# A change to a kernel

A Trainium2 kernel in Tile. Each change is traced through the code before it is run; then its result is given, and at the end why.

## The inputs

From the reference program:

~~~python
D_MODEL = 2048
BATCH = 1
SEQ = 256
DEPTH = 2
HEAD_DIM = 128
ROPE_THETA = 500000.0
ROPE_DIM = HEAD_DIM // 4
N_MEM = 256
X_HEADS = 4
MOBA_HEADS = 8
MOBA_BLOCK = 256
MOBA_TOPK = 3
MOBA_QCHUNK = 32
NSA_HEADS = 8
NSA_GROUPS = 2
NSA_CMP_LEN = 32
NSA_CMP_STRIDE = 16
NSA_SEL_LEN = 64
NSA_TOPK = 16
NSA_WINDOW = 512
NSA_QCHUNK = 64
WIN_QBLOCK = 128
RET_HEADS = 8
RET_DK = 256
RET_DV = 512
RET_CHUNK = 128
RET_THETA = 10000.0
D_FF = 5632
CONV_WIDTH = 3
N_EVEN = (DEPTH + 1) // 2
N_ODD = DEPTH // 2
RMS_EPS = 1e-6
NEG = -1e30
FORCE = 1e9
AB_SIZES = (MOBA_HEADS * HEAD_DIM,) * 3 + (NSA_HEADS * HEAD_DIM,) + (NSA_GROUPS * HEAD_DIM,) * 6 + (NSA_HEADS * 3,)
AB_COLS = sum(AB_SIZES)
C_SIZES = (RET_HEADS * RET_DK,) * 2 + (RET_HEADS * RET_DV,) * 2
C_COLS = sum(C_SIZES)
kernel_name = 'hybrid_moba_nsa_retention_convffn'
~~~

The reference program's inputs, by name, type and shape:

~~~text
x: float32 [1, 256, 2048]
mem: float32 [1, 256, 2048]
positions: int32 [1, 256]
norm_mix: float32 [2, 2048]
norm_cross: float32 [2, 2048]
norm_ffn: float32 [2, 2048]
norm_mem: float32 [2048]
norm_final: float32 [2048]
w_in_ab: float32 [1, 2048, 5656]
cmp_pe_k: float32 [1, 32, 128]
cmp_w1_k: float32 [1, 4096, 128]
cmp_w2_k: float32 [1, 128, 128]
cmp_pe_v: float32 [1, 32, 128]
cmp_w1_v: float32 [1, 4096, 128]
cmp_w2_v: float32 [1, 128, 128]
w_out_ab: float32 [1, 2048, 2048]
w_in_c: float32 [1, 2048, 12288]
ret_gn: float32 [1, 8, 512]
w_out_c: float32 [1, 4096, 2048]
w_q_x: float32 [2, 2048, 512]
w_kv_x: float32 [2, 2048, 1024]
w_o_x: float32 [2, 512, 2048]
w_up: float32 [2, 2048, 11264]
conv_w: float32 [2, 3, 11264]
conv_b: float32 [2, 11264]
w_down: float32 [2, 5632, 2048]
~~~

## The kernel

This version passes the check below.

~~~python
from contextlib import ExitStack
from collections import deque
from itertools import chain
import numpy as np
import concourse.bass as bass
import concourse.tile as tile
from concourse import mybir
from concourse._compat import with_exitstack
from concourse.masks import make_identity
F32 = mybir.dt.float32
F32R = mybir.dt.float32r
BF16 = mybir.dt.bfloat16
I32 = mybir.dt.int32
AF = mybir.ActivationFunctionType
ALU = mybir.AluOpType
AX = mybir.AxisListType
P = 128
S = 256
D = 2048
ND = D // P
EPS = 1e-6
NEG = -1e30
D_FF = 5632
NFF = D_FF // P
RET_HEADS = 8
FFN_CHUNKS = (6, 6, 8, 8, 8, 8)
MAGIC = 12582912.0
PAR, PAR_END = {}, 0
for _name, _n in (("mix", 32), ("cross", 32), ("mem", 16), ("ffn", 32), ("gn", 32), ("pe_k", 32),
                  ("pe_v", 32), ("conv0", 352), ("conv1", 352)):
    PAR[_name] = (PAR_END, PAR_END + _n)
    PAR_END += _n
def cols(c0, c1, n):
    return [(c, n) for c in range(c0, c1, n)]
WIDTHS = {
    "w_in_ab": cols(0, 2048, 256) + cols(2048, 3072, 512) + cols(3072, 5376, 256) + [(5376, 280)],
    "w_in_c": cols(0, 4096, 256) + cols(4096, 8192, 512) + cols(8192, 12288, 256),
    "w_up": cols(0, 2 * D_FF, 256),
    "w_q_x": cols(0, 512, 256),
    "w_kv_x": cols(0, 512, 256) + [(512, 512)],
    "w_out_ab": cols(0, D, 512),
    "w_out_c": cols(0, D, 512),
    "w_o_x": cols(0, D, 512),
    "w_down": cols(0, D, 512),
}
PI_IN = 3.1415925
def pieces(value, n, bits, top):
    out, rest, q = [], float(value), float(top)
    for _ in range(n):
        p = np.floor(rest / q) * q
        out.append(float(p))
        rest -= p
        q /= 2.0**bits
    out.append(float(np.float32(rest)))
    return out
@with_exitstack
def hybrid_kernel(ctx: ExitStack, tc: tile.TileContext, a, out):
    nc = tc.nc
    pe, act, dve, pool = nc.tensor, nc.scalar, nc.vector, nc.gpsimd
    sb = ctx.enter_context(tc.tile_pool(name="sb", bufs=1))
    ps = ctx.enter_context(tc.tile_pool(name="ps", bufs=1, space=bass.MemoryType.PSUM))
    count = [0]
    def new(shape, dt=F32, tag=None, bufs=1):
        count[0] += 1
        name = f"t{count[0]}"
        return sb.tile(shape, dt, name=name, tag=tag or name, bufs=bufs)
    def work(shape=(P, S), tag="w", bufs=12):
        return new(list(shape), F32, tag, bufs)
    def long():
        return new([P, 512], F32, "long", 9)
    def small(n):
        return new([P, n], F32, "small", 12)
    def acc_tile():
        count[0] += 1
        return ps.tile([P, 2, 512], F32, name=f"acc{count[0]}", tag="acc", bufs=2)
    def bank():
        count[0] += 1
        return ps.tile([P, 512], F32, name=f"bank{count[0]}", tag="bank", bufs=4)
    def slab_tile():
        return new([P, 2 * S], F32R, "xs", 32)
    ident = new([P, P])
    make_identity(nc, ident)
    ones = new([P, P])
    pool.memset(ones, 1.0)
    eps = new([P, 1])
    pool.memset(eps, EPS)
    ident_bf = new([P, P], BF16)
    def raw_tile():
        return new([P, 1024], F32, "raw", 4)
    par = new([P, PAR_END])
    def load_par(eng, *names):
        c0, c1 = PAR[names[0]][0], PAR[names[-1]][1]
        eng.dma_start(par[:, c0:c1], a["par"][:, c0:c1])
    def gain(name):
        return par[:, PAR[name][0] : PAR[name][1]]
    conv = [gain(f"conv{l}").rearrange("p (i j) -> p i j", i=4) for l in range(2)]
    def slabs4(name, i, dst, eng):
        eng.dma_start(dst, a[name][:, i * 4 * S : (i + 1) * 4 * S].rearrange("p (s t) -> p s t", t=S))
    class Norm:
        def __init__(self):
            self.sq = new([P, 8], F32, "sq", 2)
        def add(self, t, g):
            junk = new([P, 512], F32, "p", 7)
            act.activation(junk, part(t, g), AF.Square, accum_out=self.sq[:, 4 * t + g : 4 * t + g + 1])
        def column(self):
            v = small(2)
            dve.tensor_reduce(v, self.sq.rearrange("p (t i) -> p t i", t=2), axis=AX.X, op=ALU.add)
            self.c = rsqrt_of(v, D)
            return self.c
        def row_steps(self):
            self.r = new([P, S], F32, "rstd", 2)
            self.column()
            yield
            yield
            act.activation(self.r, on_rows(self.c), AF.Copy)
    def rsqrt_col(sums, n):
        b = bank()
        for t in range(2):
            pe.matmul(b[:, t : t + 1], sums[:, t * P : (t + 1) * P], ones[:, 0:1], start=True, stop=True)
        return rsqrt_of(b[:, 0:2], n)
    def rsqrt_of(sums, n, r=None):
        v = small(2)
        dve.tensor_scalar(v, sums, 1.0 / n, EPS, op0=ALU.mult, op1=ALU.add)
        i = new([P, 2], I32, "smalli", 4)
        dve.tensor_scalar(i, v.bitcast(I32), 1, None, op0=ALU.logical_shift_right)
        r = r.bitcast(I32) if r is not None else new([P, 2], I32, "rcol", 4)
        dve.tensor_scalar(r, i, -1.0, 1597463007.0, op0=ALU.mult, op1=ALU.add)
        r = r.bitcast(F32)
        dve.tensor_scalar_mul(v, v, -0.5)
        for _ in range(3):
            q = small(2)
            dve.tensor_mul(q, r, r)
            dve.tensor_mul(q, q, v)
            dve.scalar_tensor_tensor(r, q, 1.5, r, op0=ALU.add, op1=ALU.mult)
        return r
    def on_rows(col):
        b = bank()
        for t in range(2):
            pe.matmul(b[:, t * P : (t + 1) * P], col[:, t : t + 1].to_broadcast([P, P]), ident, start=True, stop=True)
        return b[:, 0:S]
    def xhat_hi(x, h, gcol):
        act.activation(x[:, 0:S], h, AF.Copy, scale=gcol)
    def xhat_lo(x, h, gcol):
        dve.scalar_tensor_tensor(x[:, S:], h, gcol, x[:, 0:S].bitcast(F32), op0=ALU.mult, op1=ALU.subtract)
    def xhat(h, gcol):
        x = slab_tile()
        xhat_hi(x, h, gcol)
        xhat_lo(x, h, gcol)
        return x
    def split(src):
        x = slab_tile()
        act.activation(x[:, 0:S], src, AF.Copy)
        dve.tensor_sub(x[:, S:], src, x[:, 0:S].bitcast(F32))
        return x
    class Weight:
        def __init__(self, name, k, layer=0):
            self.flat, self.k = a[name][layer], k
        def part(self, s, m, c0, ncol):
            o = self.k * c0 + s * P * ncol
            return self.flat[o : o + P * m * ncol].rearrange("(p f) -> p f", p=P)
    def weights(w, s0, ns, c0, ncol):
        per = 1024 // ncol
        for r0 in range(0, ns, per):
            m = min(per, ns - r0)
            raw, hi, lo = raw_tile(), new([P, 1024], F32R, "whi", 4), new([P, 1024], F32R, "wlo", 4)
            nc.sync.dma_start(raw[:, 0 : m * ncol], w.part(s0 + r0, m, c0, ncol))
            act.activation(hi[:, 0 : m * ncol], raw[:, 0 : m * ncol], AF.Copy)
            dve.tensor_sub(lo[:, 0 : m * ncol], raw[:, 0 : m * ncol], hi[:, 0 : m * ncol].bitcast(F32))
            for i in range(m):
                yield hi[:, i * ncol : (i + 1) * ncol], lo[:, i * ncol : (i + 1) * ncol]
    def product_b(w, xs, c0, evac, s0=0, n=2):
        run(product_b_steps(weights(w, s0, len(xs), c0, 2 * P), xs, evac), n=n)
    side = deque()
    def pump(n=2):
        for g in [side[i] for i in range(min(n, len(side)))]:
            if next(g, run) is run:
                side.remove(g)
    def run(*gens, n=2):
        gens = list(gens)
        while gens:
            for g in list(gens):
                if next(g, run) is run:
                    gens.remove(g)
                pump(n)
    def product_b_steps(ws, xs, evac, step=4, n=None, turn=True):
        acc = acc_tile()
        n = n or len(xs)
        for i, k0 in enumerate(range(0, n, step)):
            ks = range(k0, min(k0 + step, n))
            parts = [next(ws) for _ in ks]
            last = ks[-1] == n - 1
            kj = [(k, j) for k in ks for j in range(2)]
            jk = [(k, j) for j in range(2) for k in ks]
            def upper(order, end):
                for k, j in order:
                    pe.matmul(acc[:, j, :], parts[k - k0][0][:, j * P : (j + 1) * P], xs[k], start=(k == 0),
                              stop=(end and k == n - 1))
            def lower(order, end):
                for k, j in order:
                    pe.matmul(acc[:, j, 0:S], parts[k - k0][1][:, j * P : (j + 1) * P], xs[k][:, 0:S], start=False,
                              stop=(end and k == n - 1))
            if turn and i % 2:
                lower(kj, False)
                upper(jk if last else kj, last)
            else:
                upper(kj, False)
                lower(jk if last else kj, last)
            if not last:
                yield
        for j in range(2):
            evac(j, acc[:, j, :])
    def product_a(w, xs, c0, ncol, evac, n=2):
        run(product_a_steps(w, xs, c0, ncol, evac), n=n)
    def product_a_steps(w, xs, c0, ncol, evac, s0=0, ws=None, n=None):
        n = n or len(xs)
        ws = ws or weights(w, s0, n, c0, ncol)
        acc = acc_tile()
        for k in range(n):
            hi, lo = next(ws)
            for t in range(2):
                o = acc[:, t, 0:ncol]
                xh = xs[k][:, t * P : (t + 1) * P]
                xl = xs[k][:, S + t * P : S + (t + 1) * P]
                pe.matmul(o, xh, hi, start=(k == 0), stop=False)
                pe.matmul(o, xh, lo, start=False, stop=False)
                pe.matmul(o, xl, hi, start=False, stop=(k == n - 1))
            if (k + 1) % max(1, 1024 // ncol) == 0 and k < n - 1:
                yield
        for t in range(2):
            evac(t, acc[:, t, 0:ncol])
    def halves(acc):
        t = work()
        act.activation(t, acc[:, S:], AF.Copy)
        u = work()
        dve.tensor_add(u, acc[:, 0:S], t)
        return u
    def into(dst, acc, row):
        dve.tensor_mul(dst, halves(acc), row)
    res = [new([P, D]) for _ in range(2)]
    def part(t, g):
        return res[t][:, 512 * g : 512 * g + 512]
    def feed(norm, xs, gains):
        def turn(g):
            yield
            yield
            for s in range(4 * g, 4 * g + 4):
                b = bank()
                for t in range(2):
                    pe.transpose(b[:, t * P : (t + 1) * P], res[t][:, s * P : (s + 1) * P], ident)
                xs[s] = xhat(b[:, 0:S], gains[:, s : s + 1])
        def f(g):
            for t in range(2):
                norm.add(t, g)
            side.append(turn(g))
        return f
    w_ab = Weight("w_in_ab", D)
    xs_mix = []
    x_in = [long().rearrange("p (s t) -> p s t", t=S) for _ in range(ND // 2)]
    held = [[], []]
    ready = [deque(), deque()]
    first = [product_b_steps(iter(ready[i].popleft, None), xs_mix, lambda j, acc, i=i: held[i].append(halves(acc)), n=ND, turn=False)
             for i in range(2)]
    sums = None
    def load_x(h):
        nc.sync.dma_start(x_in[h].rearrange("p s t -> p (s t)"), a["x"][:, 2 * h * S : (2 * h + 2) * S])
    act.activation(new([P, 1]), eps, AF.Copy, scale=eps)
    engines = {mybir.EngineType.Activation, mybir.EngineType.DVE, mybir.EngineType.PE}
    with tc.manual_schedule(engines=engines):
        load_par(nc.sync, "mix")
        first_raw = raw_tile()
        for h in range(2):
            load_x(h)
            nc.sync.dma_start(first_raw[:, 512 * h : 512 * h + 512], w_ab.part(0, 4, 4096, 256)[:, 512 * h : 512 * h + 512])
        for i in range(5):
            if i < 4:
                raws = [first_raw if i == 0 else raw_tile(), raw_tile()]
                his = [new([P, 1024], F32R, "whi", 4) for _ in range(2)]
                los = [new([P, 1024], F32R, "wlo", 4) for _ in range(2)]
                for q in range(2):
                    if i or q:
                        nc.sync.dma_start(raws[q], w_ab.part(4 * i, 4, 4096 + 256 * q, 256))
                for h in {0: (2, 3), 1: (4, 5, 6, 7)}.get(i, ()):
                    load_x(h)
                for k in range(4):
                    s = 4 * i + k
                    xs_mix.append(slab_tile())
                    g = gain("mix")[:, s : s + 1]
                    xhat_hi(xs_mix[s], x_in[s // 2][:, s % 2, :], g)
                    c = slice(k * 256, k * 256 + 256)
                    if i == 0:
                        dve.tensor_copy(his[0][:, c], raws[0][:, c])
                    xhat_lo(xs_mix[s], x_in[s // 2][:, s % 2, :], g)
                for q in range(2):
                    if i or q:
                        act.activation(his[q], raws[q], AF.Copy)
                    dve.tensor_sub(los[q], raws[q], his[q].bitcast(F32))
                    ready[q].extend((his[q][:, c : c + 256], los[q][:, c : c + 256]) for c in range(0, 1024, 256))
            if i > 0:
                for g in first:
                    next(g, None)
            if i < 4:
                for h in range(2):
                    x2 = x_in[2 * i + h].rearrange("p s t -> p (s t)")
                    if sums is None:
                        sums = long()
                        act.activation(sums, x2, AF.Square)
                    else:
                        sq = long()
                        act.activation(sq, x2, AF.Square)
                        dve.tensor_add(sums, sums, sq)
    col = new([P, 2])
    row = new([P, S], F32, "rstd", 2)
    kcv = [long().rearrange("p (g n) -> p g n", g=2) for _ in range(2)]
    tri = new([P, P], BF16)
    cmask = new([P, 2, 16])
    def setup_steps():
        load_par(pool, "cross", "pe_v")
        tri_f = work((P, P))
        pool.dma_start(tri_f, a["c_tri"])
        dve.tensor_copy(tri, tri_f)
        dve.tensor_copy(ident_bf, ident)
        pool.dma_start(cmask, a["c_cmask"])
        yield
        load_par(pool, "conv0", "conv1")
        for t in range(2):
            nc.sync.dma_start(res[t], a["rows"][t * P : (t + 1) * P, :])
    sin_l, cos_l = {}, {}
    def angle_steps(l):
        posi = new([P, S], I32, "w", 12)
        pool.dma_start(posi, a["positions"][0].partition_broadcast(P))
        yield
        yield
        x, y, k = work(), work(), work()
        dve.tensor_copy(k, posi)
        dve.tensor_scalar_mul(x, k, cst[:, 1 - l : 2 - l])
        for period, parts in ((two_pi * 4096, pieces(two_pi * 4096, 6, 7, 256.0)),
                              (two_pi, pieces(two_pi, 4, 7, 2.0**-4))):
            dve.tensor_scalar(k, x, 1.0 / period, MAGIC, op0=ALU.mult, op1=ALU.add)
            dve.tensor_scalar(k, k, MAGIC, None, op0=ALU.subtract)
            for i, c in enumerate(parts):
                dve.scalar_tensor_tensor(x, k, -c, x, op0=ALU.mult, op1=ALU.add)
                if i % 3 == 2:
                    yield
        dve.tensor_scalar(y, x, np.pi / 2, -two_pi, op0=ALU.is_gt, op1=ALU.mult)
        dve.scalar_tensor_tensor(y, x, np.pi / 2, y, op0=ALU.add, op1=ALU.add)
        for src, dst in ((x, sin_l), (y, cos_l)):
            dve.tensor_scalar(src, src, PI_IN, -PI_IN, op0=ALU.min, op1=ALU.max)
            dst[l] = new([P, S]) if l else new([P, S], F32, "k", 12)
            act.activation(dst[l], src, AF.Sin)
    two_pi = 2.0 * np.pi
    cst = new([P, 4])
    pool.dma_start(cst, a["c_cols"])
    def softmax(s, spans, scale=1.0, gate=None):
        p = new([P, 512], F32, "p", 7)
        nm, sm, r = small(2), small(2), small(2)
        for t, (c0, c1) in enumerate(spans):
            dve.tensor_reduce(nm[:, t : t + 1], s[:, c0:c1], axis=AX.X, op=ALU.max, negate=True)
        if scale != 1.0:
            dve.tensor_scalar_mul(nm, nm, scale)
        for t, (c0, c1) in enumerate(spans):
            act.activation(p[:, c0:c1], s[:, c0:c1], AF.Exp, bias=nm[:, t : t + 1], scale=scale,
                           accum_out=sm[:, t : t + 1])
        dve.reciprocal(r, sm)
        if gate is not None:
            dve.tensor_mul(r, r, gate)
        for t, (c0, c1) in enumerate(spans):
            dve.tensor_scalar_mul(p[:, c0:c1], p[:, c0:c1], r[:, t : t + 1])
        return p
    def transposed(p, blocks, width):
        b = bank()
        for i, (t, kb) in enumerate(blocks):
            c = t * width + kb * P
            pe.transpose(b[:, i * P : (i + 1) * P], p[:, c : c + P], ident)
        n = len(blocks) * P
        pt = new([P, 512], F32, "p", 7)
        act.activation(pt[:, 0:n], b[:, 0:n], AF.Copy)
        return pt
    CAUSAL = ((0, P), (P, 3 * P))
    def causal(q, k, gate=None):
        s = bank()
        pe.matmul(s[:, 0:P], q[:, 0:P], k[:, 0:P], start=True, stop=False)
        pe.matmul(s[:, 0:P], ident_bf, tri, start=False, stop=True)
        pe.matmul(s[:, P : 3 * P], q[:, P:], k, start=True, stop=False)
        pe.matmul(s[:, 2 * P : 3 * P], ident_bf, tri, start=False, stop=True)
        return softmax(s, CAUSAL, 1.0, gate)
    def causal_t(p):
        return transposed(p, [(0, 0), (0, 1), (0, 2)], 0)
    def pv(o, v, pt, c0, first=True, last=True):
        pe.matmul(o[:, 0:S], v[0][:, c0 : c0 + P], pt[:, 0:S], start=first, stop=False)
        pe.matmul(o[:, P:S], v[1][:, c0 : c0 + P], pt[:, S : 3 * P], start=False, stop=last)
    mem_rms = []
    def mem_part(i):
        m = raw_tile()
        nc.sync.dma_start(m, a["mem"][:, 4 * i * S : (4 * i + 4) * S])
        return m
    def mem_rms_steps():
        total = new([P, S])
        for i in range(4):
            m = mem_part(i)
            act.activation(m, m, AF.Square)
            dve.tensor_add(m[:, 0:512], m[:, 0:512], m[:, 512:])
            if i == 0:
                dve.tensor_add(total, m[:, 0:S], m[:, S : 2 * S])
            else:
                dve.tensor_add(m[:, 0:S], m[:, 0:S], m[:, S : 2 * S])
                dve.tensor_add(total, total, m[:, 0:S])
            yield
            yield
        c = new([P, 2])
        b = bank()
        for t in range(2):
            pe.matmul(b[:, t : t + 1], total[:, t * P : (t + 1) * P], ones[:, 0:1], start=True, stop=True)
        rsqrt_of(b[:, 0:2], D, c)
        yield
        yield
        act.activation(total, on_rows(c), AF.Copy)
        mem_rms.extend((total, c))
    def cross(l, xs, norm, head_done):
        scale = P**-0.5
        qt, kt = [], []
        def ev_q(j, acc):
            q = new([P, S], F32, "k", 12)
            into(q, acc, norm.r)
            qt.append(q)
        xm = []
        w_q, w_kv, w_o = Weight("w_q_x", D, l), Weight("w_kv_x", D, l), Weight("w_o_x", 512, l)
        def mem_steps():
            for i in range(4):
                m = mem_part(i)
                for s in range(4):
                    xm.append(xhat(m[:, s * S : (s + 1) * S], gain("mem")[:, 4 * i + s : 4 * i + s + 1]))
                yield
        side.extend((norm.row_steps(), mem_steps()))
        run(*[product_b_steps(weights(w_q, 0, ND, 2 * P * blk, 2 * P), xs, ev_q) for blk in range(2)], n=4)
        def ev_k(j, acc):
            k = new([P, S], F32, "k", 12)
            into(k, acc, mem_rms[0])
            kt.append(k)
        os, vs = [None] * 4, []
        def head(h):
            yield
            s = bank()
            for t in range(2):
                pe.matmul(s[:, t * S : (t + 1) * S], qt[h][:, t * P : (t + 1) * P], kt[h], start=True, stop=True)
            p = softmax(s, ((0, S), (S, 2 * S)), scale)
            yield
            yield
            yield
            pt = transposed(p, [(t, kb) for kb in range(2) for t in range(2)], S)
            while not vs:
                yield
            o = bank()
            for kb in range(2):
                pe.matmul(o[:, 0:S], vs[kb][:, h * P : (h + 1) * P], pt[:, kb * S : (kb + 1) * S], start=(kb == 0), stop=(kb == 1))
            os[h] = split(o[:, 0:S])
        for blk in range(2):
            product_b(w_kv, xm, blk * 2 * P, ev_k, n=4)
            side.extend(head(2 * blk + i) for i in range(2))
        v = [long(), long()]
        product_a(w_kv, xm, 512, 512, lambda t, acc: act.activation(v[t], acc, AF.Copy, scale=mem_rms[1][:, t : t + 1]),
                  n=4)
        vs.extend(v)
        while side:
            pump(4)
        out_product(w_o, os, 0, head_done)
    def residual(g, done=None):
        def ev(t, acc):
            dve.tensor_add(part(t, g), part(t, g), acc)
            if t and done is not None:
                done(g)
        return ev
    def out_product(w, xs, s0, done=None):
        for g in range(4):
            run(product_a_steps(w, xs, 512 * g, 512, residual(g, done), s0=s0))
    def mixer_ab(xs, row, col, kcv):
        w = w_ab
        scale = P**-0.5
        cos_k, cos_q, row_q = new([P, S], F32, "tabs", 3), new([P, S], F32, "tabs", 3), new([P, S], F32, "tabs", 3)
        sin_k = new([32, S])
        def start_steps():
            b = bank()
            for t in range(2):
                for h in range(2):
                    c = h * S + t * P
                    pe.matmul(b[:, t : t + 1], sums[:, c : c + P], ones[:, 0:1], start=(h == 0), stop=(h == 1))
            rsqrt_of(b[:, 0:2], D, col)
            yield
            yield
            act.activation(row, on_rows(col), AF.Copy)
            for i in range(2):
                for j in range(2):
                    dve.tensor_mul(kcv[i][:, j, :], held[i][j], row)
            yield from angle_steps(0)
            dve.tensor_copy(cos_k, row)
            dve.tensor_mul(cos_k[0:32, :], row[0:32, :], cos_l[0][0:32, :])
            dve.tensor_scalar_mul(cos_q, cos_k, scale)
            dve.tensor_scalar_mul(row_q, row, scale)
            dve.scalar_tensor_tensor(sin_k, sin_l[0][0:32, :], cst[0:32, 2:3], row[0:32, :], op0=ALU.mult, op1=ALU.mult)
        swap = [(i + 16) % 32 for i in range(32)]
        def rotated(dst, u, isq):
            m = work()
            dve.stream_shuffle(m[0:32, :], u[0:32, :], swap)
            dve.tensor_mul(dst, u, cos_q if isq else cos_k)
            dve.scalar_tensor_tensor(m[0:32, :], m[0:32, :], scale if isq else 1.0, sin_k, op0=ALU.mult, op1=ALU.mult)
            dve.tensor_add(dst[0:32, :], dst[0:32, :], m[0:32, :])
        def block(c0, ev):
            product_b(w, xs, c0, ev)
        def compress(i, kind, t, done):
            w1 = a["cmp_w1_" + kind][0].rearrange("(l d) j -> d l j", d=P)
            rs = []
            for f in range(8):
                r = new([P, 512], F32, "xs", 32).rearrange("p (l j) -> p l j", j=P)
                nc.sync.dma_start(r, w1[:, 4 * f : 4 * f + 4, :])
                rs.append(r)
            for _ in range(4):
                yield
            v = t.rearrange("p g (n l) -> p l g n", l=16)
            es = []
            for f in range(2):
                pe_t = gain("pe_" + kind)[:, 16 * f : 16 * f + 16]
                e = long()[:, 0:480].rearrange("p (l g n) -> p l g n", l=16, g=2)
                for g in range(2):
                    dve.tensor_add(e[:, :, g, :], v[:, :, g, f : f + 15], pe_t.unsqueeze(2).to_broadcast([P, 16, 15]))
                es.append(e)
            hp = bank()
            w2 = new([P, P], F32, "cmp_w2", 1)
            nc.sync.dma_start(w2, a["cmp_w2_" + kind][0])
            for f in range(4):
                yield
                for li in range(8):
                    ll = 8 * f + li
                    pe.matmul(hp[:, 0:30], rs[ll // 4][:, ll % 4, :], es[f // 2][:, ll % 16].rearrange("p g n -> p (g n)"),
                              start=(ll == 0), stop=(ll == 31))
            ex = small(32)
            act.activation(ex[:, 0:30], hp[:, 0:30], AF.Exp, scale=-1.0)
            dve.tensor_scalar_add(ex[:, 0:30], ex[:, 0:30], 1.0)
            dve.reciprocal(ex[:, 0:30], ex[:, 0:30])
            if kind == "k":
                hs = small(32)
                dve.tensor_mul(hs[:, 0:30], hp[:, 0:30], ex[:, 0:30])
                yield
                yield
                b = bank()
                pe.matmul(b[:, 0:30], w2, hs[:, 0:30], start=True, stop=True)
                kc = new([P, 2, 15])
                dve.tensor_copy(kc.rearrange("p g n -> p (g n)"), b[:, 0:30])
                done.append(kc)
            else:
                hss = []
                for g in range(2):
                    hs = new([P, 4, 32], F32, "cmp_hs", 2)
                    pool.memset(hs, 0.0)
                    for r in range(4):
                        dve.tensor_mul(hs[:, r, 0:15], hp[:, 15 * g : 15 * g + 15], ex[:, 15 * g : 15 * g + 15])
                    hss.append(hs)
                yield
                yield
                vcs = []
                for g in range(2):
                    b = bank()
                    pe.matmul(b[:, 0:P], hss[g].rearrange("p r n -> p (r n)"), w2, start=True, stop=True)
                    vc = new([P, P])
                    dve.tensor_copy(vc, b[:, 0:P])
                    vcs.append(vc)
                done.append(vcs)
        vs = long().rearrange("p (t c) -> p t c", t=2)
        vw = long().rearrange("p (t c) -> p t c", t=2)
        ks = [long().rearrange("p (g n) -> p g n", g=2) for _ in range(2)]
        gate = new([P, 2, 24])
        def ev_w(t, acc):
            act.activation(vw[:, t, :], acc[:, 0:256], AF.Copy, scale=col[:, t : t + 1])
            dve.tensor_scalar(gate[:, t, :], acc[:, 256:280], col[:, t : t + 1], -1.0, op0=ALU.mult, op1=ALU.mult)
        comp = []
        side.extend((start_steps(), setup_steps()))
        side.append(compress(0, "k", kcv[0], comp))
        product_a(w, xs, 4864, 256, lambda t, acc: act.activation(vs[:, t, :], acc, AF.Copy, scale=col[:, t : t + 1]))
        product_a(w, xs, 5376, 280, ev_w)
        act.activation(gate, gate, AF.Exp)
        dve.tensor_scalar_add(gate, gate, 1.0)
        dve.reciprocal(gate, gate)
        side.append(compress(1, "v", kcv[1], comp))
        block(4608, lambda j, acc: rotated(ks[0][:, j, :], halves(acc), False))
        block(5120, lambda j, acc: rotated(ks[1][:, j, :], halves(acc), False))
        gate_v = gate.rearrange("p t (h c) -> p t h c", c=3)
        def nsa_queries(g, blk, qr, qu):
            def ev(j, acc):
                u = halves(acc)
                q0 = new([P, S], F32, "k", 12)
                dve.tensor_mul(q0, u, row_q)
                q1 = new([P, S], F32, "k", 12)
                rotated(q1, u, True)
                qu.append(q0)
                qr.append(q1)
            block(3072 + (2 * g + blk) * 2 * P, ev)
        def nsa_group(g, qr, qu):
            yield
            yield
            while not comp:
                yield
            sc = bank()
            scv = sc[:, 0:128].rearrange("p (t r n) -> p t r n", t=2, r=4)
            for t in range(2):
                for r in range(4):
                    pe.matmul(scv[:, t, r, 0:15], qu[r][:, t * P : (t + 1) * P], comp[0][:, g, :], start=True, stop=True)
            e = work((P, 2, 4, 16))
            pcp = work((P, 2, 4, 32))
            pool.memset(pcp, 0.0)
            for t in range(2):
                dve.tensor_add(e[:, t, :, 0:15], scv[:, t, :, 0:15],
                               cmask[:, t, 0:15].unsqueeze(1).to_broadcast([P, 4, 15]))
            mx = small(8)
            mxv = mx.rearrange("p (t r) -> p t r", t=2)
            dve.tensor_reduce(mxv, e[:, :, :, 0:15], axis=AX.X, op=ALU.max)
            dve.tensor_scalar_max(mx, mx, -1e29)
            for t in range(2):
                dve.tensor_sub(e[:, t, :, 0:15], e[:, t, :, 0:15],
                               mxv[:, t, :].unsqueeze(2).to_broadcast([P, 4, 15]))
            act.activation(e[:, :, :, 0:15], e[:, :, :, 0:15], AF.Exp)
            sm = small(8)
            smv = sm.rearrange("p (t r) -> p t r", t=2)
            dve.tensor_reduce(smv, e[:, :, :, 0:15], axis=AX.X, op=ALU.add)
            dve.tensor_scalar_max(sm, sm, 1e-30)
            dve.reciprocal(sm, sm)
            dve.tensor_mul(smv, smv, gate_v[:, :, 4 * g : 4 * g + 4, 0])
            for t in range(2):
                dve.tensor_mul(pcp[:, t, :, 0:15], e[:, t, :, 0:15],
                               smv[:, t, :].unsqueeze(2).to_broadcast([P, 4, 15]))
            side.extend(nsa_head(g, r, qr[r]) for r in range(4))
            yield
            yield
            yield
            b = bank()
            for t in range(2):
                pe.transpose(b[:, t * P : (t + 1) * P], pcp[:, t].rearrange("p r n -> p (r n)"), ident)
            pct = work()
            dve.tensor_copy(pct, b[:, 0:S])
            pcts[g] = pct
        def nsa_head(g, r, q):
            h = 4 * g + r
            p_s = causal(q, ks[0][:, g, :], gate_v[:, :, h, 1])
            p_w = causal(q, ks[1][:, g, :], gate_v[:, :, h, 2])
            yield
            yield
            t_s = causal_t(p_s)
            yield
            t_w = causal_t(p_w)
            yield
            while len(comp) < 2:
                yield
            vc = comp[1]
            o = bank()
            pe.matmul(o[:, 0:S], vc[g][32 * r : 32 * r + 32, :], pcts[g][32 * r : 32 * r + 32, :], start=True, stop=False)
            pv(o, (vs[:, 0], vs[:, 1]), t_s, g * P, first=False, last=False)
            pv(o, (vw[:, 0], vw[:, 1]), t_w, g * P, first=False)
            os[8 + h] = split(o[:, 0:S])
        def moba_head(i, q, k, v):
            yield
            yield
            p = causal(q, k)
            yield
            yield
            t = causal_t(p)
            yield
            o = bank()
            pv(o, v, t, (i % 4) * P)
            os[i] = split(o[:, 0:S])
        os, pcts = [None] * 16, {}
        for g in range(2):
            qr, qu = [], []
            for blk in range(2):
                nsa_queries(g, blk, qr, qu)
            side.append(nsa_group(g, qr, qu))
        for quad in range(2):
            v = [long(), long()]
            product_a(w, xs, 2048 + quad * 512, 512,
                      lambda t, acc: act.activation(v[t], acc, AF.Copy, scale=col[:, t : t + 1]))
            for pair in range(2):
                i0 = 4 * quad + 2 * pair
                qs, kk = [], []
                def evq(j, acc):
                    q = new([P, S], F32, "k", 12)
                    rotated(q, halves(acc), True)
                    qs.append(q)
                def evk(j, acc):
                    k = new([P, S], F32, "k", 12)
                    rotated(k, halves(acc), False)
                    kk.append(k)
                block(i0 * P, evq)
                block(1024 + i0 * P, evk)
                side.extend(moba_head(i0 + j, qs[j], kk[j], v) for j in range(2))
        order = list(range(8, 16)) + list(range(0, 8))
        return order, os
    def ffn(l, xs, norm, done):
        side.append(norm.row_steps())
        cp = conv[l]
        w_up, w_down = Weight("w_up", D, l), Weight("w_down", D_FF, l)
        def convolved(acc, j):
            t = work()
            act.activation(t, acc[:, S:], AF.Copy)
            u = long()[:, 0 : S + 2]
            pool.memset(u[:, 0:2], 0.0)
            dve.tensor_add(t, acc[:, 0:S], t)
            dve.tensor_mul(u[:, 2:], t, norm.r)
            c = work()
            act.activation(c, u[:, 2:], AF.Identity, bias=cp[:, 3, j : j + 1], scale=cp[:, 2, j : j + 1])
            dve.scalar_tensor_tensor(c, u[:, 1 : S + 1], cp[:, 1, j : j + 1], c, op0=ALU.mult, op1=ALU.add)
            dve.scalar_tensor_tensor(c, u[:, 0:S], cp[:, 0, j : j + 1], c, op0=ALU.mult, op1=ALU.add)
            return c
        def up(s0, n):
            os = []
            for pair in range(n // 2):
                j0 = s0 + 2 * pair
                gs = []
                def ev_gate(j, acc):
                    c = convolved(acc, j0 + j)
                    sg = new([P, S], F32, "k", 12)
                    act.activation(sg, c, AF.Silu)
                    gs.append(sg)
                def ev_val(j, acc):
                    c = convolved(acc, NFF + j0 + j)
                    dve.tensor_mul(c, c, gs[j])
                    os.append(split(c))
                product_b(w_up, xs, j0 * P, ev_gate, n=4)
                product_b(w_up, xs, (NFF + j0) * P, ev_val)
            return os
        s0, prev = 0, None
        for n in FFN_CHUNKS:
            os = up(s0, n)
            if prev is not None:
                out_product(w_down, prev[1], prev[0])
            prev = (s0, os)
            s0 += n
        out_product(w_down, prev[1], prev[0], done)
    def mixer_c(xs, norm, done):
        w = Weight("w_in_c", D)
        w_out = Weight("w_out_c", 2 * D)
        cos_r, sin_r = new([P, S], F32, "tabs", 3), new([P, S], F32, "tabs", 3)
        def start_steps():
            yield from norm.row_steps()
            dve.tensor_mul(cos_r, cos_l[1], norm.r)
            dve.tensor_mul(sin_r, sin_l[1], norm.r)
        side.append(start_steps())
        def rot_block(c0):
            us = []
            product_b(w, xs, c0, lambda j, acc: us.append(halves(acc)))
            r = long().rearrange("p (d n) -> p d n", d=2)
            m = work()
            dve.tensor_mul(r[:, 0, :], us[0], cos_r)
            dve.tensor_mul(m, us[1], sin_r)
            dve.tensor_sub(r[:, 0, :], r[:, 0, :], m)
            m = work()
            dve.tensor_mul(r[:, 1, :], us[0], sin_r)
            dve.tensor_mul(m, us[1], cos_r)
            dve.tensor_add(r[:, 1, :], r[:, 1, :], m)
            return r
        def head(h):
            dec = new([P, S], F32, "k", 12)
            pool.dma_start(dec, a["c_decay"][h])
            q = rot_block(h * 2 * P)
            k = rot_block(D + h * 2 * P)
            v = [long(), long()]
            def ev_v(t, acc):
                sm = small(1)
                act.activation(v[t], acc, AF.Identity, scale=norm.c[:, t : t + 1], accum_out=sm)
                dve.tensor_scalar_mul(sm, sm, -1.0 / 512)
                dve.tensor_scalar_add(v[t], v[t], sm)
            product_a(w, xs, 2 * D + h * 512, 512, ev_v)
            sgs = []
            y = [long(), long()]
            def ev_g(j, acc):
                u = work()
                into(u, acc, norm.r)
                g = new([P, S], F32, "k", 12)
                act.activation(g, u, AF.Silu)
                sgs.append(g)
            def attend():
                sp = bank()
                for d in range(2):
                    pe.matmul(sp[:, 0:S], k[:, d, 0:P], q[:, d, :], start=(d == 0), stop=(d == 1))
                for d in range(2):
                    pe.matmul(sp[:, S : S + P], k[:, d, P:], q[:, d, P:], start=(d == 0), stop=(d == 1))
                pr = new([P, 512], F32, "p", 7)
                dve.tensor_mul(pr[:, 0:S], sp[:, 0:S], dec)
                dve.tensor_mul(pr[:, S : S + P], sp[:, S : S + P], dec[:, 0:P])
                yield
                ssq = None
                for half in range(2):
                    b = bank()
                    for i in range(2):
                        c0 = (2 * half + i) * P
                        o = b[:, i * S : (i + 1) * S]
                        pe.matmul(o, v[0][:, c0 : c0 + P], pr[:, 0:S], start=True, stop=False)
                        pe.matmul(o[:, P:], v[1][:, c0 : c0 + P], pr[:, S : S + P], start=False, stop=True)
                    act.activation(y[half], b, AF.Copy)
                    sq = new([P, 512], F32, "p", 7)
                    act.activation(sq, b, AF.Square)
                    part = work()
                    dve.tensor_add(part, sq[:, 0:S], sq[:, S:])
                    if half:
                        dve.tensor_add(ssq, ssq, part)
                    else:
                        ssq = part
                yield
                yield
                c = rsqrt_col(ssq, 512)
                yield
                yield
                yield
                rs = work()
                act.activation(rs, on_rows(c), AF.Copy)
                for s in range(4):
                    ys = y[s // 2][:, s % 2 * S : (s % 2 + 1) * S]
                    dve.scalar_tensor_tensor(ys, ys, gain("gn")[:, 4 * h + s : 4 * h + s + 1], rs, op0=ALU.mult, op1=ALU.mult)
            side.append(attend())
            for blk in range(2):
                product_b(w, xs, 2 * D + 4096 + h * 512 + blk * 2 * P, ev_g)
            assert not side
            os = []
            for s in range(4):
                z = work()
                dve.tensor_mul(z, y[s // 2][:, s % 2 * S : (s % 2 + 1) * S], sgs[s])
                os.append(split(z))
            return os
        prev = None
        for hp in range(RET_HEADS // 2):
            os = head(2 * hp) + head(2 * hp + 1)
            if prev is not None:
                out_product(w_out, prev[1], prev[0])
            prev = (8 * hp, os)
        out_product(w_out, prev[1], prev[0], done)
    class Ordered:
        def __init__(self, order, os):
            self.order, self.os = order, os
        def __getitem__(self, k):
            return self.os[self.order[k]]
    def stage(gains):
        norm, xs = Norm(), [None] * ND
        return norm, xs, feed(norm, xs, gains)
    def mix_out(g, os, done):
        w = Weight("w_out_ab", D)
        ws = chain(weights(w, 8, 8, g * 512, 512), weights(w, 0, 8, g * 512, 512))
        return product_a_steps(None, os, 0, 512, residual(g, done), ws=ws, n=ND)
    def layers():
        os = Ordered(*mixer_ab(xs_mix, row, col, kcv))
        norm, xs, done = stage(gain("cross"))
        run(mix_out(0, os, done), mix_out(1, os, done))
        assert not any(x is None for x in os.os)
        side.extend((angle_steps(1), mem_rms_steps()))
        for g in range(2, 4):
            run(mix_out(g, os, done), n=4)
        n_ffn, xs_f, done = stage(gain("ffn"))
        cross(0, xs, norm, done)
        n_mix, xs_m, done = stage(gain("mix")[:, ND:])
        ffn(0, xs_f, n_ffn, done)
        norm, xs, done = stage(gain("cross")[:, ND:])
        mixer_c(xs_m, n_mix, done)
        n_ffn, xs_f, done = stage(gain("ffn")[:, ND:])
        cross(1, xs, norm, done)
        norm = Norm()
        gains = [long() for _ in range(4)]
        for g in range(4):
            pool.dma_start(gains[g], a["norm_final"][g * 512 : (g + 1) * 512].partition_broadcast(P))
        ys = {}
        def final(g):
            for t in range(2):
                norm.add(t, g)
                ys[t, g] = new([P, 512], F32, "xs", 32)
                dve.tensor_mul(ys[t, g], part(t, g), gains[g])
        ffn(1, xs_f, n_ffn, final)
        c = norm.column()
        for g in range(4):
            for t in range(2):
                y = ys[t, g]
                if t == 0:
                    dve.tensor_scalar_mul(y, y, c[:, t : t + 1])
                else:
                    act.activation(y, y, AF.Copy, scale=c[:, t : t + 1])
                (nc.sync if t == 0 else act).dma_start(out[0, t * P : (t + 1) * P, g * 512 : (g + 1) * 512], y)
    with tc.manual_schedule(engines={mybir.EngineType.PE}):
        layers()
def constants():
    q, k = np.arange(P)[:, None], np.arange(P)[None, :]
    tri = np.where(k <= q, 0.0, NEG).astype(np.float32)
    tok = np.arange(2)[None, :, None] * P + np.arange(P)[:, None, None]
    cmask = np.where(np.arange(16)[None, None, :] * 16 + 31 <= tok, 0.0, NEG).astype(np.float32)
    def inv(theta, half):
        e = -np.arange(half, dtype=np.float32) / np.float32(half)
        return np.power(np.float64(np.float32(theta)), e.astype(np.float64)).astype(np.float32)
    cols = np.zeros((P, 4), np.float32)
    cols[:, 0] = inv(10000.0, 128)
    cols[:, 1] = inv(500000.0, 16)[np.arange(P) % 16]
    cols[:, 2] = np.where(np.arange(P) % 32 < 16, -1.0, 1.0)
    g = 1.0 - 2.0 ** (-5.0 - np.arange(RET_HEADS))
    n, m = np.arange(2 * P)[None, None, :], np.arange(P)[None, :, None]
    decay = np.where(n >= m, g[:, None, None] ** np.maximum(n - m, 0), 0.0) / 16.0
    return {"c_tri": tri, "c_cmask": cmask, "c_cols": cols, "c_decay": decay.astype(np.float32)}
def columns(v):
    return np.ascontiguousarray(v.reshape(-1, P).T)
def features(v):
    return np.ascontiguousarray(v[0].T.reshape(ND, P, S).transpose(1, 0, 2).reshape(P, ND * S))
def laid_out(name, w):
    groups = FFN_CHUNKS if name == "w_down" else (w.shape[1] // P,)
    out = []
    for c0, n in WIDTHS[name]:
        s0 = 0
        for g in groups:
            for r0 in range(0, g, 1024 // n):
                m = min(1024 // n, g - r0)
                r = (s0 + r0) * P
                part = w[:, r : r + m * P, c0 : c0 + n].reshape(-1, m, P, n).transpose(0, 2, 1, 3)
                out.append(part.reshape(-1, m * P * n))
            s0 += g
    return np.concatenate(out, axis=1)
def arranged(inputs):
    data = {k: np.ascontiguousarray(inputs[k]) for k in ("positions", "cmp_w1_k", "cmp_w2_k", "cmp_w1_v", "cmp_w2_v")}
    data["x"], data["mem"] = features(inputs["x"]), features(inputs["mem"])
    data["rows"], data["norm_final"] = np.ascontiguousarray(inputs["x"][0]), np.ascontiguousarray(inputs["norm_final"])
    par = {"mix": inputs["norm_mix"], "cross": inputs["norm_cross"], "mem": inputs["norm_mem"], "ffn": inputs["norm_ffn"],
           "gn": inputs["ret_gn"], "pe_k": inputs["cmp_pe_k"], "pe_v": inputs["cmp_pe_v"]}
    for l in range(2):
        par[f"conv{l}"] = np.concatenate([inputs["conv_w"][l], inputs["conv_b"][l][None]])
    data["par"] = np.concatenate([columns(par[k]) for k in PAR], axis=1)
    for name in WIDTHS:
        data[name] = laid_out(name, inputs[name])
    return data
def kernel(**inputs):
    import concourse.bacc as _bacc
    from concourse.bass_utils import run_bass_kernel_spmd as _run
    nc = _bacc.Bacc("TRN2", target_bir_lowering=False, num_devices=1)
    arrays, args = {}, {}
    data = arranged({k: np.asarray(v) for k, v in inputs.items()})
    data.update(constants())
    for name, v in data.items():
        arrays[f"in_{name}_dram"] = v
        args[name] = nc.dram_tensor(f"in_{name}_dram", v.shape, mybir.dt.from_np(v.dtype), kind="ExternalInput").ap()
    out = nc.dram_tensor("out_0_dram", (1, S, D), F32, kind="ExternalOutput").ap()
    with tile.TileContext(nc) as tc:
        hybrid_kernel(tc, args, out)
    r = _run(nc, [arrays], core_ids=[0])
    return r.results[0]["out_0_dram"]
~~~

## The check

Each version is built for the chip and then run in the instruction-level simulator with its race detector on. The run must end, and the outputs must be finite and agree with the reference within bounds. A version can fail by a data race, a semaphore race, a deadlock, NaN or inf, wrong values, a read of memory that it has not written, or a refusal by the build. The simulator fills memory that was never written with NaN and refuses most reads of bytes that still belong to an earlier tile. Tile gives a tile its slot at its first write; tiles of one tag take their slots in the order in which the code first writes them, while other ready work may be reordered; a deadlock over slots is found when the kernel is built. The race detector takes semaphore waits and drains, with what follows from them, as order. Queue order serves between TensorE's matmuls and transposes, except in the row-tile case below; on another engine it does not order a compute instruction's write after an earlier compute instruction's read, whatever the distance. It also counts as data races, when nothing orders them, two engines on one PSUM bank and 32-partition quadrant, reads included; two matmuls from different row tiles of one tiling mode into one bank and quadrant; and two Pool instructions in which different Q7 cores both read or both write the same 16 partitions, the cores being counted from each operand's start partition. A wait on an engine's compute instruction covers its earlier compute instructions. Most reads of SBUF or PSUM bytes last written under another tensor's name are refused, padding included.

## Change 1, to the kernel above

~~~diff
--- before.py
+++ after.py
@@ -23,7 +23,7 @@
 D_FF = 5632
 NFF = D_FF // P
 RET_HEADS = 8
-FFN_CHUNKS = (6, 6, 8, 8, 8, 8)
+FFN_CHUNKS = ((6, 6, 8, 8, 8, 8), (8, 8, 8, 8, 6, 4, 2))
 MAGIC = 12582912.0
 PAR, PAR_END = {}, 0
 for _name, _n in (("mix", 32), ("cross", 32), ("mem", 16), ("ffn", 32), ("gn", 32), ("pe_k", 32),
@@ -118,17 +118,17 @@
         for t in range(2):
             pe.matmul(b[:, t : t + 1], sums[:, t * P : (t + 1) * P], ones[:, 0:1], start=True, stop=True)
         return rsqrt_of(b[:, 0:2], n)
-    def rsqrt_of(sums, n, r=None):
-        v = small(2)
+    def rsqrt_of(sums, n, r=None, m=2):
+        v = small(2)[:, 0:m]
         dve.tensor_scalar(v, sums, 1.0 / n, EPS, op0=ALU.mult, op1=ALU.add)
-        i = new([P, 2], I32, "smalli", 4)
+        i = new([P, 2], I32, "smalli", 4)[:, 0:m]
         dve.tensor_scalar(i, v.bitcast(I32), 1, None, op0=ALU.logical_shift_right)
-        r = r.bitcast(I32) if r is not None else new([P, 2], I32, "rcol", 4)
+        r = r.bitcast(I32) if r is not None else new([P, 2], I32, "rcol", 4)[:, 0:m]
         dve.tensor_scalar(r, i, -1.0, 1597463007.0, op0=ALU.mult, op1=ALU.add)
         r = r.bitcast(F32)
         dve.tensor_scalar_mul(v, v, -0.5)
         for _ in range(3):
-            q = small(2)
+            q = small(2)[:, 0:m]
             dve.tensor_mul(q, r, r)
             dve.tensor_mul(q, q, v)
             dve.scalar_tensor_tensor(r, q, 1.5, r, op0=ALU.add, op1=ALU.mult)
@@ -690,7 +690,7 @@
                 side.extend(moba_head(i0 + j, qs[j], kk[j], v) for j in range(2))
         order = list(range(8, 16)) + list(range(0, 8))
         return order, os
-    def ffn(l, xs, norm, done):
+    def ffn(l, xs, norm, done=None, last=None):
         side.append(norm.row_steps())
         cp = conv[l]
         w_up, w_down = Weight("w_up", D, l), Weight("w_down", D_FF, l)
@@ -724,13 +724,16 @@
                 product_b(w_up, xs, (NFF + j0) * P, ev_val)
             return os
         s0, prev = 0, None
-        for n in FFN_CHUNKS:
+        for n in FFN_CHUNKS[l]:
             os = up(s0, n)
             if prev is not None:
                 out_product(w_down, prev[1], prev[0])
             prev = (s0, os)
             s0 += n
-        out_product(w_down, prev[1], prev[0], done)
+        if last is None:
+            out_product(w_down, prev[1], prev[0], done)
+        else:
+            last(w_down, prev[1], prev[0])
     def mixer_c(xs, norm, done):
         w = Weight("w_in_c", D)
         w_out = Weight("w_out_c", 2 * D)
@@ -860,22 +863,45 @@
         gains = [long() for _ in range(4)]
         for g in range(4):
             pool.dma_start(gains[g], a["norm_final"][g * 512 : (g + 1) * 512].partition_broadcast(P))
-        ys = {}
-        def final(g):
+        def finish(w, xs, s0):
+            ns = len(xs)
+            ws = []
+            for g in range(4):
+                raw = raw_tile()
+                nc.sync.dma_start(raw[:, 0 : ns * 512], w.part(s0, ns, 512 * g, 512))
+                for k in range(ns):
+                    hi, lo = new([P, 512], F32R, "xs", 32), new([P, 512], F32R, "xs", 32)
+                    r = raw[:, 512 * k : 512 * k + 512]
+                    act.activation(hi, r, AF.Copy)
+                    dve.tensor_sub(lo, r, hi.bitcast(F32))
+                    ws.append((hi, lo))
+            accs = [acc_tile(), acc_tile()]
+            outs = {0: [a[:, i, :] for a in accs for i in range(2)], 1: [bank() for _ in range(4)]}
             for t in range(2):
-                norm.add(t, g)
-                ys[t, g] = new([P, 512], F32, "xs", 32)
-                dve.tensor_mul(ys[t, g], part(t, g), gains[g])
-        ffn(1, xs_f, n_ffn, final)
-        c = norm.column()
-        for g in range(4):
-            for t in range(2):
-                y = ys[t, g]
-                if t == 0:
-                    dve.tensor_scalar_mul(y, y, c[:, t : t + 1])
-                else:
-                    act.activation(y, y, AF.Copy, scale=c[:, t : t + 1])
-                (nc.sync if t == 0 else act).dma_start(out[0, t * P : (t + 1) * P, g * 512 : (g + 1) * 512], y)
+                ys = []
+                for g in range(4):
+                    o = outs[t][g]
+                    for k in range(ns):
+                        hi, lo = ws[g * ns + k]
+                        xh, xl = xs[k][:, t * P : (t + 1) * P], xs[k][:, S + t * P : S + (t + 1) * P]
+                        pe.matmul(o, xh, hi, start=(k == 0), stop=False)
+                        pe.matmul(o, xh, lo, start=False, stop=False)
+                        pe.matmul(o, xl, hi, start=False, stop=(k == ns - 1))
+                    residual(g)(t, o)
+                    norm.add(t, g)
+                    y = new([P, 512], F32, "xs", 32)
+                    dve.tensor_mul(y, part(t, g), gains[g])
+                    ys.append(y)
+                v = small(2)[:, 0:1]
+                dve.tensor_reduce(v, norm.sq[:, 4 * t : 4 * t + 4], axis=AX.X, op=ALU.add)
+                c = rsqrt_of(v, D, m=1)
+                for g, y in enumerate(ys):
+                    if g % 2:
+                        act.activation(y, y, AF.Copy, scale=c)
+                    else:
+                        dve.tensor_scalar_mul(y, y, c)
+                    (act if g % 2 else nc.sync).dma_start(out[0, t * P : (t + 1) * P, g * 512 : (g + 1) * 512], y)
+        ffn(1, xs_f, n_ffn, last=finish)
     with tc.manual_schedule(engines={mybir.EngineType.PE}):
         layers()
 def constants():
@@ -899,17 +925,12 @@
 def features(v):
     return np.ascontiguousarray(v[0].T.reshape(ND, P, S).transpose(1, 0, 2).reshape(P, ND * S))
 def laid_out(name, w):
-    groups = FFN_CHUNKS if name == "w_down" else (w.shape[1] // P,)
     out = []
     for c0, n in WIDTHS[name]:
-        s0 = 0
-        for g in groups:
-            for r0 in range(0, g, 1024 // n):
-                m = min(1024 // n, g - r0)
-                r = (s0 + r0) * P
-                part = w[:, r : r + m * P, c0 : c0 + n].reshape(-1, m, P, n).transpose(0, 2, 1, 3)
-                out.append(part.reshape(-1, m * P * n))
-            s0 += g
+        for r in range(0, w.shape[1], 1024 // n * P):
+            m = min(1024 // n, w.shape[1] // P - r // P)
+            part = w[:, r : r + m * P, c0 : c0 + n].reshape(-1, m, P, n).transpose(0, 2, 1, 3)
+            out.append(part.reshape(-1, m * P * n))
     return np.concatenate(out, axis=1)
 def arranged(inputs):
     data = {k: np.ascontiguousarray(inputs[k]) for k in ("positions", "cmp_w1_k", "cmp_w2_k", "cmp_w1_v", "cmp_w2_v")}
~~~

### Trace

1. Hunks, in order.
   - `FFN_CHUNKS` becomes a pair of tuples, one for each layer.
   - `rsqrt_of` gains `m=2` and slices its `small`, `smalli` and `rcol` tiles to `[:, 0:m]`.
   - `ffn` takes `done=None, last=None`, indexes `FFN_CHUNKS[l]`, and may hand the last chunk to `last`.
   - `layers` replaces `final` and the tail with `finish`. It touches tags `raw`, `xs`, `acc`, `bank`, `p`, `small`, `smalli` and `rcol`, plus `norm.sq`, `res` and `out`.
   - `laid_out` drops the `groups` loop.

2. Chunk sums. Layer 0: 6+6+8·4 = 44. Layer 1: 8·4+6+4+2 = 44 = `NFF`. All are even, so `n // 2` pairs cover each. Layer 1 starts are s0 = 0, 8, 16, 24, 32, 38, 42.

3. Does the host layout still match the reads? `Weight.part` uses `o = self.k * c0 + s * P * ncol`.
   - For `w_down`, n = 512 gives pieces of two slabs, r stepping by 256 up to 5632: 22 pieces per column block. Reads start at an even s and take m = 2, because every chunk is even. The old grouping also cut into pairs, so the bytes are unchanged.
   - For the 280-wide block of `w_in_ab`, the step is 3·128 = 384, with r = 0..1920 and m = min(3, 16 − 15) = 1 at the end. `weights` has `per = 3` and m = 1 at r0 = 15. Equal.
   - `w_o_x` (k = 512, n = 512) gives two pieces. `w_out_ab` read from s = 8 starts on an even slab.

   `for r in range(0, w.shape[1], 1024 // n * P)` closes this.

4. `rsqrt_of` callers with m = 2. `[:, 0:2]` covers the whole tile, and `.bitcast` on a slice is already used in `xhat_lo` (`x[:, 0:S].bitcast(F32)`). Where `r` is passed (`col`, `c` in `mem_rms_steps`), only the dtype view is taken, as before. With m = 1, every operand is `[P, 1]`: `sums` is filled by `tensor_reduce`, `v` from `sums`, `i` from `v`, `r` from `i`, `q` from `r`. Column 1 is neither written nor read, so no unwritten bytes are read. The integer arithmetic and three Newton steps are unchanged. The returned `[P, 1]` fits `scale=c` and `tensor_scalar_mul(y, y, c)`.

5. Names in `finish`. In `outs = {0: [a[:, i, :] for a in accs for i in range(2)], ...}`, does `a` shadow the input dict? The comprehension has its own scope, and `layers` reads `a["norm_final"]` outside it. `norm` is the `Norm()` assigned just above, and it stays bound to that when `finish` runs. `part(t, g)` is the outer function. `residual(g)(t, o)` has `done` None and so only adds.

6. Weights in `finish`, with s0 = 42, ns = 2. For g = 0, the offset is 42·65536 and the length 128·1024. For g = 3, the base is 5632·1536 plus the same offset, ending at 5632·1536 + 44·65536, which is 5632·2048, the end of the flat row. Each raw fills columns 0:1024, with slab k at 512k. `ws[g * ns + k]` runs from 0 to 7, matching the append order. `raw` has four slots and four raws.

7. Slots of `xs` (32). Could the build deadlock? During layer 1, `xs_f` holds 16, the previous chunk 8 and the current one 8: exactly 32. Chunk 3 needs chunk 1's slots, and `out_product` of chunk 1 precedes `up` of chunk 3 in the PE order, so they come free. At the start, `cross`'s four `os` slabs are consumed by its own `out_product`, earlier on PE than the first `up`.

   At `finish`, 16 `hi`/`lo` tiles are asked for while `xs_f` (16), the 4-chunk and the 2-chunk may live. The users of `xs_f` and the 4-chunk are PE instructions placed before `finish`'s matmuls, and none needs the new tiles, so those slots drain. Afterwards 2 + 16 + 8 `ys` = 26 fit.

8. PSUM slots. `accs` takes both `acc` slots (four banks), `outs[1]` four `bank` slots, eight in all. Are other `bank` users interleaved? `finish` does not pump, and `rsqrt_of` allocates no PSUM. Earlier `side` generators, the ffn `row_steps` and the feed turns, need three calls each and are exhausted during the many `run` turns of layer 1. The last `out_product`'s accumulators are emptied by DVE adds that wait only on earlier matmuls. No cycle.

9. Accumulation and bank conflict. Each group fills one bank (512 fp32), starts with `start=(k == 0)`, and finishes before the next group. The Trainium skill says a starting matmul clears written bits over its whole bank and quadrants; here no other open group is in that bank. While DVE reads bank 0 of `accs[0]`, PE writes bank 1: different banks do not collide. The residual read of a bank follows that bank's last matmul through Tile's dependency. Matmul operands are F32R `[P,128]` and `[P,512]`, all at partition 0, with K = 128.

10. Mathematics: per g and t, the sum is xh·hi + xh·lo + xl·hi, the same three terms as `product_a_steps`. Chunks 0..41 have been added to `res` by earlier `out_product` calls; the next add to `part(t, g)` is tracked on the same tile.

11. Norm columns. `norm.add(t, g)` writes `sq[:, 4t+g]`. The reduce for t = 0 reads columns 0:4, all written by its four adds; columns 4:8 are untouched then and unread. For t = 1 it reads 4:8. The division by `D` is unchanged, and `c` for t covers token rows t·128 onward, matching the output slice.

12. Tail. `y` is written by DVE, scaled in place by ACT (odd g) or DVE (even g), then sent by the queue of `act` or `nc.sync`. Tile orders each through `y`'s dependencies. The eight output slices are disjoint. `gains` still occupy four of nine `long` slots through the ffn, leaving five for `convolved`, as many as before. `junk` rotates through seven `p` slots, and `rcol` needs two more of four.

13. Weighing. No fault was found. The riskiest new access is the 16 weight tiles in `xs` beside a live `xs_f`; the PE order, with `last(w_down, prev[1], prev[0])` after every `up` and `out_product`, closes it. A residual risk lies in slot bookkeeping inside the build. The forecast is that this version passes.

Verdict before the run: it passes the check (chance of passing: 88 in 100).

### Result

The version passed the check. It also gave the right result on a Trainium2 chip.

## Why change 1 passed

A near version read memory that it had not written, or went out of bounds:

~~~text
RuntimeError: Attempt to read data for sbuf tensor t2386_12053 (id: 2155) accessed memory that's potentially conflicting with
  - t84_377 (line 66, id: 87)
~~~

From that version to this one:

~~~diff
--- before.py
+++ after.py
@@ -24,5 +24,5 @@
 NFF = D_FF // P
 RET_HEADS = 8
-FFN_CHUNKS = (8, 8, 8, 8, 6, 4, 2)
+FFN_CHUNKS = ((6, 6, 8, 8, 8, 8), (8, 8, 8, 8, 6, 4, 2))
 MAGIC = 12582912.0
 PAR, PAR_END = {}, 0
@@ -725,5 +725,5 @@
             return os
         s0, prev = 0, None
-        for n in FFN_CHUNKS:
+        for n in FFN_CHUNKS[l]:
             os = up(s0, n)
             if prev is not None:
@@ -926,15 +926,10 @@
     return np.ascontiguousarray(v[0].T.reshape(ND, P, S).transpose(1, 0, 2).reshape(P, ND * S))
 def laid_out(name, w):
-    groups = FFN_CHUNKS if name == "w_down" else (w.shape[1] // P,)
     out = []
     for c0, n in WIDTHS[name]:
-        s0 = 0
-        for g in groups:
-            for r0 in range(0, g, 1024 // n):
-                m = min(1024 // n, g - r0)
-                r = (s0 + r0) * P
-                part = w[:, r : r + m * P, c0 : c0 + n].reshape(-1, m, P, n).transpose(0, 2, 1, 3)
-                out.append(part.reshape(-1, m * P * n))
-            s0 += g
+        for r in range(0, w.shape[1], 1024 // n * P):
+            m = min(1024 // n, w.shape[1] // P - r // P)
+            part = w[:, r : r + m * P, c0 : c0 + n].reshape(-1, m, P, n).transpose(0, 2, 1, 3)
+            out.append(part.reshape(-1, m * P * n))
     return np.concatenate(out, axis=1)
 def arranged(inputs):
~~~

Layer 0 could most easily have broken. `ffn(0, xs_f, n_ffn, done)` ends by queuing feed turns on `side`, and `mixer_c` queues its `start_steps` behind them. `pump` advances only the first two entries, and `cos_r` is written only on the third step of `start_steps`.

With a last chunk of 8, each `product_a_steps` takes four steps, so turn 3 enters `mixer_c` alone, one step taken. The first `rot_block` has four pumps: turn 3 ends on the second, and `start_steps` writes `cos_r` on the third, before the block reads it. `FFN_CHUNKS[l]` keeps that 8 for layer 0; layer 1's 2 goes to `finish`, which queues no turn.

The near version gave layer 0 the last chunk 2. Each `product_a_steps` then takes one step, giving four pumps in all, so turns 2 and 3 remain ahead of `start_steps`. Turn 3 ends on `rot_block`'s third pump, and `start_steps` has taken only two steps when `dve.tensor_mul(r[:, 0, :], us[0], cos_r)` is issued. By count of the tiles requested, with turns 2 and 3 still unfinished, t2386 is `cos_r` and t84 is `row_q`, of the same tag `tabs`. The refusal of bytes held under another tensor comes from the check's rule and the message.

The trace in hindsight. Recounted, 6+6+8·4 and 8·4+6+4+2 both give 44, and the last read ends at 5632·2048. The forecast was right, resting mainly on steps 3, 7 and 8. The result settles the doubt over slots in step 13. The trace left out the generator order: it counted three calls per generator in step 8, but only for layer 1, and did not check layer 0's unchanged last chunk of 8 against `start_steps` in `mixer_c`.

To carry over. When a change resizes the last chunk of a loop that advances queued generators, count the pumps left before the first read of what those generators write, for each layer separately.
